# A change to a kernel

A Trainium2 kernel in Tile. Each change is traced through the code before it is run; then its result is given, and at the end why.

## The inputs

From the reference program:

~~~python
D_MODEL = 1024
BATCH = 1
SEQ = 512
DEPTH = 1
HEAD_DIM = 64
N_ATTN_HEADS = 8
N_HGRN_HEADS = 8
ATTN_WIDTH = N_ATTN_HEADS * HEAD_DIM
HGRN_WIDTH = N_HGRN_HEADS * HEAD_DIM
MIX_WIDTH = ATTN_WIDTH + HGRN_WIDTH
IN_PROJ_WIDTH = 3 * ATTN_WIDTH + 4 * HGRN_WIDTH
DILATED_CONFIGS = ((128, 1), (512, 4), (2048, 16))
ATTN_BLOCK = 128
HGRN_CHUNK = 32
N_GROUPS = 4
EXPERTS_PER_GROUP = 8
N_EXPERTS = N_GROUPS * EXPERTS_PER_GROUP
EXPERT_TOP_K = 2
D_EXPERT = 512
MOE_BLOCK = 128
EPS = 1e-6
DEPTH_2 = 2
GRID_W = 64
CTX_LEN = 256
N_EVEN = (DEPTH_2 + 1) // 2
N_ODD = DEPTH_2 // 2
D_FF = 4 * D_MODEL
N_MOD = 6
F32 = jnp.float32
MLA_HEADS = 8
MLA_NOPE = 64
MLA_ROPE = 32
MLA_V = 64
MLA_QK = MLA_NOPE + MLA_ROPE
MLA_Q_RANK = 3 * D_MODEL // 8
MLA_KV_RANK = D_MODEL // 4
ROPE_THETA = 10000.0
Q_BLOCK = 128
GLA_HEADS = 4
GLA_DK = 64
GLA_DV = 128
GLA_GATE_RANK = 16
GLA_GATE_NORM = 16.0
GLA_CHUNK = 64
GDN_HEADS = 8
GDN_DK = 64
GDN_DV = 128
GDN_CONV = 3
GDN_CHUNK = 64
def setup_inputs(seed=0):
    out = dict(first_inputs(seed))
    for name, value in second_inputs(seed + 1).items():
        if name != "x":
            out[name + "_2"] = value
    return out
def setup_inputs(seed=0):
    import zlib
    import numpy as np
    out = dict(_drawn_inputs(seed))
    spreads = {}
    factors = {'b_group': 4.838,
     'b_router': 4.939,
     'norm1_w_2': 2.678,
     'mla_q_norm_2': 8.0,
     'mla_w_uq_2': 3.189,
     'mla_kv_norm_2': 8.0,
     'gla_gate_bias_2': 8.0,
     'gla_o_norm_2': 7.632,
     'gdn_o_norm_2': 27.261,
     'norm2_w_2': 5.972}
    for name, (base, spread) in spreads.items():
        noise = np.random.default_rng([zlib.crc32(name.encode()), seed]).standard_normal(out[name].shape)
        drawn = base * np.exp(spread * noise) if base else spread * noise
        out[name] = jnp.asarray(drawn.astype(out[name].dtype))
    for name, factor in factors.items():
        out[name] = (out[name] * factor).astype(out[name].dtype)
    return out
~~~

## The kernel

This version passes the check below. Parts that the changes do not touch are left out, as marked.

~~~python
import math
from contextlib import ExitStack, contextmanager
import numpy as np
import concourse.bass as bass
import concourse.tile as tile
from concourse import mybir
F32 = mybir.dt.float32
F32R = mybir.dt.float32r
I32 = mybir.dt.int32
U32 = mybir.dt.uint32
AF = mybir.ActivationFunctionType
ALU = mybir.AluOpType
# ... lines 13 to 42 left out
def consts_moe():
# ... lines 44 to 49 left out
    c["first"] = r(np.concatenate([np.tile(8.0 - np.arange(4), 4), np.tile(8.0 - np.arange(8), 4)]))
# ... lines 51 to 86 left out
GROUPS = {"all": consts_all, "mix1": consts_mix1, "moe": consts_moe, "b2": consts_b2, "gdn": consts_gdn}
# ... lines 88 to 104 left out
class Ref:
    __slots__ = ("base", "d", "chain")
    def __init__(self, base, d, chain=()):
        self.base, self.d, self.chain = base, d, chain
    def __getitem__(self, k):
        return Ref(self.base, self.d[k], self.chain + (("__getitem__", (k,), {}),))
    def _do(self, f, a, k):
        return Ref(self.base, getattr(self.d, f)(*a, **k), self.chain + ((f, a, k),))
# ... lines 113 to 121 left out
    def real(self):
        r = self.base.make()
# ... lines 124 to 126 left out
    def region(self):
        row = self.base.row
        p0, f0 = divmod(self.d.offset, row)
        p1, f1 = p0, f0
        for st, n in self.d.ap:
            if st and st % row == 0:
                p1 += (n - 1) * (st // row)
            elif st > 0:
                f1 += (n - 1) * st
            elif st < 0:
                f0 += (n - 1) * st
        return p0, p1, f0, f1
class Base:
# ... lines 140 to 145 stand in the diff
        self.group = False
    def make(self):
        if self.t is None:
            self.t = self._make()
        return self.t
class Pool_:
    def __init__(self, rec, pool, psum=False):
        self.rec, self.pool, self.psum = rec, pool, psum
    def tile(self, shape, dtype, name=None, tag=None, bufs=1, padded_shape=None):
        k = dict(name=name, bufs=bufs)
        if tag is not None:
            k["tag"] = tag
        if padded_shape is not None:
            k["padded_shape"] = padded_shape
        row = int(np.prod(shape[1:]))
        key = (tuple(shape), dtype)
        d = self.rec.dummies.get(key)
        if d is None:
            d = self.rec.dummies[key] = self.rec.dummy.dram_tensor(f"d{len(self.rec.dummies)}", tuple(shape), dtype, kind="Internal").ap()
        tg = (id(self.pool), tag) if tag is not None else None
# ... lines 166 to 172 stand in the diff
    def __init__(self, rec, name):
        self.rec, self.name = rec, name
    def __getattr__(self, method):
        return lambda *a, **k: self.rec.call(self.name, method, a, k)
class Rec:
    ENG = ("tensor", "vector", "scalar", "gpsimd", "sync")
    def __init__(self, tc):
        import concourse.bacc as bacc
        self.tc, self.real = tc, tc.nc
        self.dummy = bacc.Bacc("TRN2", target_bir_lowering=False, num_devices=1)
        self.dummies = {}
# ... lines 184 to 189 stand in the diff
        b.t = ap
        return Ref(b, ap)
    def call(self, eng, method, a, k):
        if self.now:
            return self.emit(eng, method, a, k)
# ... lines 195 to 198 left out
        for n, v in k.items():
            if n in ("in_offset", "out_offset") and v is not None:
# ... lines 201 to 206 left out
        acc = eng == "tensor" and method == "matmul" and not (k.get("start") and k.get("stop"))
        if acc:
            out.base.group = True
        c, lat = self.cost(eng, method, a, k, out, reads)
        u = self.units[-1] if self.units else None
        if eng == "tensor" and u is not None and u.eng == "tensor" and u.key is out.base and u.cost < 3000:
            u.calls.append((eng, method, a, k))
            u.cost += c
# ... lines 215 to 221 stand in the diff
    def emit(self, eng, method, a, k):
        f = lambda v: v.real() if isinstance(v, Ref) else v
        kw = {}
        for n, v in k.items():
            if n in ("in_offset", "out_offset") and v is not None:
                v = bass.IndirectOffsetOnAxis(ap=v[0].real(), axis=v[1])
            kw[n] = f(v)
        return getattr(getattr(self.real, eng), method)(*[f(v) for v in a], **kw)
    def cost(self, eng, method, a, k, out, reads):
        n = int(np.prod(out.shape[1:])) if len(out.shape) > 1 else 1
        if eng == "tensor":
# ... lines 233 to 248 left out
        ps = out.base.psum or any(r.base.psum for r in reads)
        if eng == "vector":
# ... lines 251 to 257 left out
        if eng == "scalar":
# ... lines 259 to 264 left out
    def link(self):
        bases = []
        for u in self.units:
            u.pred, u.succ = {}, []
        for u in self.units:
            for ref, w in u.uses:
                b = ref.base
                if b.first is None:
                    b.first, b.acc = u.idx, []
                    bases.append(b)
                b.last = u.idx
                reg = ref.region()
                if b.group and u.eng == "tensor" and w:
                    reg = (reg[0], reg[1], 0, b.row)
                keep = []
                for v, r, vw in b.acc:
                    if v is not u and (w or vw) and r[0] <= reg[1] and reg[0] <= r[1] and r[2] <= reg[3] and reg[2] <= r[3]:
                        lat = 0.0 if v.eng == u.eng else (v.lat if vw else min(v.lat, LAT))
                        u.pred[v.idx] = max(u.pred.get(v.idx, 0.0), lat)
                    if not (w and v is not u and reg[0] <= r[0] and r[1] <= reg[1] and reg[2] <= r[2] and r[3] <= reg[3]):
                        keep.append((v, r, vw))
                b.acc = keep
                b.acc.append((u, reg, w))
        for u in self.units:
            u.refs = u.uses
            u.uses = {id(r.base): r.base for r, _ in u.uses if r.base.tag is not None}
            for b in u.uses.values():
                b.left += 1
# ... lines 293 to 299 stand in the diff
        U = self.units
        N = len(U)
        bases = self.link()
        tags = {}
        for b in bases:
            if b.tag is not None:
                bufs, prof = tags.setdefault(b.tag, (b.bufs, np.zeros(N + 1, np.int32)))
                prof[b.first:b.last + 1] += 1
        for t, (bufs, prof) in tags.items():
            if prof.max() > bufs:
                at = int(prof.argmax())
                names = sorted({b.name for b in bases if b.tag == t and b.first <= at <= b.last})
                raise ValueError(f"{t[1]}: {prof.max()} tiles of {bufs} in use: {names}")
        self.peak = {t[1]: (int(p.max()), n) for t, (n, p) in tags.items()}
        free = {t: [0.0] * bufs for t, (bufs, _) in tags.items()}
        eng = {e: 0.0 for e in self.ENG}
        wait = {e: [] for e in self.ENG}
        can = {e: [] for e in self.ENG}
        stuck = {t: [] for t in tags}
# ... lines 319 to 335 stand in the diff
                for t in {b.tag for b in new}:
                    k = sum(b.tag == t for b in new)
                    bufs, prof = tags[t]
                    if len(free[t]) < k or cur < u.idx and int(prof[cur:u.idx].max()) + k > bufs:
                        return None, t
                    at = max(at, heapq.nsmallest(k, free[t])[-1])
            return at, None
        while len(order) < N:
            best = None
            for e in self.ENG:
                w, c, now = wait[e], can[e], eng[e]
# ... lines 347 to 357 stand in the diff
                    p, i = heapq.heappop(c)
                    if done[i]:
                        continue
                    at, t = tiles(U[i])
                    if t is not None:
# ... lines 363 to 369 stand in the diff
                    if st <= now or len(put) >= 4:
# ... lines 371 to 376 stand in the diff
                for t in stuck:
                    for p, i in stuck[t]:
                        heapq.heappush(can[U[i].eng], (p, i))
                    stuck[t] = []
                if not any(can.values()):
                    raise ValueError("nothing can go on")
                st, t = tiles(U[cur])
                if t is not None:
                    raise ValueError(f"no tile for {U[cur].calls[0][:2]} of {t}")
                best = (max(st, eng[U[cur].eng], U[cur].ready), cur, U[cur].eng)
            st, i, e = best
            u = U[i]
            u.start = st
            end = st + u.cost
            eng[e] = end if e != "sync" else st + u.cost
            order.append(i)
            done[i] = 1
            old = cur
            for b in u.uses.values():
# ... lines 396 to 401 stand in the diff
                heapq.heappop(free[b.tag])
            while cur < N and done[cur]:
                cur += 1
            again = set()
            for b in u.uses.values():
# ... lines 407 to 412 stand in the diff
                    heapq.heappush(free[b.tag], b.end)
                    again.add(b.tag)
# ... lines 415 to 421 stand in the diff
                for _ in range(6):
                    if stuck[t]:
                        p, j = heapq.heappop(stuck[t])
                        heapq.heappush(can[U[j].eng], (p, j))
            for s, lat in u.succ:
                v = U[s]
# ... lines 428 to 434 stand in the diff
        if not self.units:
            return
        order = self.schedule()
        for i in order:
            for c in self.units[i].calls:
                self.emit(*c)
        for u in self.units:
            for ref, _ in u.refs:
                b = ref.base
                b.first, b.acc, b.group, b.left, b.end, b.live = None, [], False, 0, 0.0, False
                if not b.dram:
                    b.tag = None
        self.units = []
class Stream:
# ... lines 449 to 452 left out
    def t(self, w=None, dt=F32, name="t"):
        return self.sb.tile([P, w or self.T], dt, name=self.b.nm(name), tag="t", bufs=self.b.nt, padded_shape=[P, 512])
# ... lines 455 to 480 left out
    def mm3(self, out, ah, al, bh, bl, first, last, skip=False):
        mm = self.nc.tensor.matmul
        mm(out, ah, bh, start=first, stop=False, skip_group_check=skip)
        mm(out, ah, bl, start=False, stop=False, skip_group_check=skip)
        mm(out, al, bh, start=False, stop=last, skip_group_check=skip)
    def gemmT(self, units, xs, evict, k0=0, cols=256):
# ... lines 487 to 489 left out
        for u, W in enumerate(units):
# ... lines 491 to 493 left out
            else:
                pg = [self.pq()[:, :T] for _ in range(M)]
# ... lines 496 to 507 left out
    def gemmN(self, units, xs, evict):
        xh, xl = xs
        NB = self.T // P
        for u, W in enumerate(units):
            q = [self.pq() for _ in range(NB // 2)]
# ... lines 513 to 525 left out
    def rstds(self, groups, n, heads=1):
        nc, c, T = self.nc, self.c, self.T
        NB, G = T // P, len(groups)
        ps = self.pq()
        ind = c["ch64"] if heads == 2 else c["ones"][:, :1]
        w = NB * heads * G
        psv = ps[:, :w].rearrange("p (t g h) -> p t g h", t=NB, h=heads)
        for g, tiles in enumerate(groups):
            acc = [None, None]
            for k, x in enumerate(tiles):
                q = self.t(name="sq")
                nc.scalar.activation(q, x, AF.Square)
                i = k % 2
                if acc[i] is None:
                    acc[i] = q
                else:
                    (nc.gpsimd if i else nc.vector).tensor_add(acc[i], acc[i], q)
            acc = [a for a in acc if a is not None]
            for t in range(NB):
                for i, a in enumerate(acc):
                    nc.tensor.matmul(psv[:, t, g], a[:, t * P:(t + 1) * P], ind, start=i == 0, stop=i == len(acc) - 1)
        sm = self.sb.tile([P, 3, w], F32, name=self.b.nm("rs"), tag="rs", bufs=6, padded_shape=[P, 3, 32])
        r = self.newton(sm, ps[:, :w], n)
        rv = r.rearrange("p (t g h) -> p t g h", t=NB, h=heads)
        def spread(g):
            pb = self.pq()
            for h in range(heads):
                d = self.t(name="dg")
                nc.vector.tensor_mul(d.rearrange("p (t j) -> p t j", j=P), c["ident"][:, None, :].to_broadcast([P, NB, P]),
                                     rv[:, :, g, h:h + 1].to_broadcast([P, NB, P]))
                nc.tensor.matmul(pb[:, :T], c["ones"] if heads == 1 else c["half"][:, h * P:(h + 1) * P], d,
                                 start=h == 0, stop=h == heads - 1)
            return pb[:, :T]
        return spread
    def newton(self, sm, ss, n):
        nc = self.nc
        m, r, u = (sm[:, i] for i in range(3))
        nc.vector.tensor_scalar(m, ss, 1.0 / n, EPS, op0=ALU.mult, op1=ALU.add)
# ... lines 564 to 566 left out
        nc.vector.scalar_tensor_tensor(u, u, -0.5, r, op0=ALU.mult, op1=ALU.mult)
# ... lines 568 to 595 left out
class B:
# ... lines 597 to 603 left out
    def start(self):
        nc, tc = self.nc, self.tc
        e = self.es.enter_context
        pool = lambda name, **k: Pool_(nc, e(tc.tile_pool(name=name, bufs=1, **k)), "space" in k)
        self.cp, self.wp, self.ps = pool("cp"), pool("wp"), pool("ps", space=PSUM)
        nc.real.scalar.preload_act_table_set("natural_log_exp_and_others")
        self.c = {}
        self.consts(self.cp, "all")
        self.c["rst64"], self.c["rst64r"] = self.c["r64"][:, :512], self.c["r64"][:, 1:513]
# ... lines 613 to 627 left out
    def mixer1(self, s, out):
        nc, tc, I, c = self.nc, self.tc, self.I, self.c
        x = self.x_tiles("x", load="xT")
        self.consts(self.sb, "mix1")
        vv = s.sb.tile([P, 28], F32, name="m1vec")
        nc.sync.dma_start(vv, I["vec1"])
        g1, ga, gh_, gam = vv[:, 0:8], vv[:, 8:12], vv[:, 12:16], vv[:, 16:24]
        xs = s.norm(x, g1)
        lbt = s.sb.tile([P, 6, 4], F32, name="lbt")
        mx, e0, e1, lb, oml = (lbt[:, i] for i in range(5))
        nc.vector.tensor_max(mx, gam[:, 0:4], gam[:, 4:8])
        nc.vector.tensor_sub(e0, gam[:, 0:4], mx)
        nc.vector.tensor_sub(e1, gam[:, 4:8], mx)
        nc.scalar.activation(lbt[:, 1:3], lbt[:, 1:3], AF.Exp)
        nc.vector.tensor_add(mx, e0, e1)
        nc.vector.reciprocal(mx, mx)
        nc.vector.tensor_mul(lb, e0, mx)
        nc.vector.tensor_mul(oml, e1, mx)
        W = I["w_in"]
        hT, iN = s.blk(12, name="hT"), [s.t(512, name="iN") for _ in range(4)]
        s.gemmT([W[u] for u in range(6, 12)], xs, lambda m, p: (
            nc.vector.tensor_scalar(hT[m], p, -80.0, None, op0=ALU.max) if 4 <= m < 8 else s.copy(hT[m], p)))
        s.gemmN([W[12], W[13]], xs, lambda u, t, p: s.copy(iN[t][:, u * 256:(u + 1) * 256], p))
        mix = [None] * 8
        qkT, vN = self.x_tiles("qk"), [s.t(512, name="vN") for _ in range(4)]
        self.hgrn(s, hT, iN, lb, oml, gh_, mix)
        s.gemmT([W[u] for u in range(0, 4)], xs, lambda m, p: s.copy(qkT[m], p))
        s.gemmN([W[4], W[5]], xs, lambda u, t, p: s.copy(vN[t][:, u * 256:(u + 1) * 256], p))
        self.attn1(s, qkT, vN, ga, mix)
        x = self.x_tiles("x", load="xT")
        mh = s.split_all(mix)
        s.gemmT([I["w_out"][u] for u in range(4)], mh, lambda m, p: nc.vector.tensor_add(x[m], x[m], p))
        out += x
    def attn1(self, s, qkT, vN, ga, mix):
        nc, tc, c = self.nc, self.tc, self.c
        ao = s.blk(4, name="ao")
        for hp in range(4):
            bias = [s.t(name="ab") for _ in range(2)]
            for a in range(2):
                h = 2 * hp + a
                nc.vector.scalar_tensor_tensor(bias[a], c["dist"], c["slope"][:, h:h + 1], c["logm"], op0=ALU.mult, op1=ALU.add)
            po = s.pq()
            for i in range(4):
                n = (i + 1) * P
                prs, pTs = [], []
                for a in range(2):
# ... lines 674 to 679 left out
                    nc.vector.tensor_tensor_reduce(pr[:, :n], ss[:, :n], bias[a][:, 512 - n:], 0.125, -3.0e38,
                                                   op0=ALU.add, op1=ALU.max, accum_out=sm[:, 0:1])
                    nc.vector.tensor_scalar(sm[:, 1:2], sm[:, 0:1], -1.0, None, op0=ALU.mult)
                    nc.scalar.activation(pr[:, :n], pr[:, :n], AF.Exp, bias=sm[:, 1:2], accum_out=sm[:, 2:3])
                    nc.vector.reciprocal(sm[:, 3:4], sm[:, 2:3])
                    nc.vector.tensor_scalar(pr[:, :n], pr[:, :n], sm[:, 3:4], None, op0=ALU.mult)
# ... lines 686 to 697 left out
        r = s.rstds([ao], 512)(0)
        for k in range(4):
            nc.vector.scalar_tensor_tensor(ao[k], ao[k], ga[:, k:k + 1], r, op0=ALU.mult, op1=ALU.mult)
            mix[k] = ao[k]
    def hgrn(self, s, hT, iN, lb, oml, gain, mix):
# ... lines 703 to 710 left out
        for p in range(4):
# ... lines 712 to 719 left out
            nc.vector.tensor_tensor_scan(b, c["rst32"], f, 0.0, ALU.mult, ALU.add)
# ... lines 721 to 732 left out
            nc.vector.scalar_tensor_tensor(ke, sn, oml[:, p:p + 1], ke, op0=ALU.mult, op1=ALU.mult)
            nc.vector.scalar_tensor_tensor(ki, sn, oml[:, p:p + 1], ki, op0=ALU.mult, op1=ALU.mult)
# ... lines 735 to 753 left out
            St = [s.t(name="S") for _ in range(2)]
# ... lines 755 to 757 left out
            for n in range(1, NCH - 1):
                nc.vector.scalar_tensor_tensor(S(n), S(n - 1), dec[:, n:n + 1], dSn(n), op0=ALU.mult, op1=ALU.add)
# ... lines 760 to 778 left out
                            nc.tensor.matmul(po[r:r + 64, n * C:(n + 1) * C], S(n - 1)[r:r + 64], q[r:r + 64, n * C:(n + 1) * C],
                                             start=False, stop=n == 4 * bk + 3)
            o = s.t(name="ho")
            nc.scalar.copy(o, po)
            rs = s.rstds([[o]], 64, heads=2)(0)
# ... lines 784 to 790 stand in the diff
    cp = b.sb
    b.consts(cp, "moe")
    gv = cp.tile([P, 8], F32, name="n2g")
    nc.sync.dma_start(gv, I["norm2_g"])
    wr = cp.tile([P, 8, 36], F32, name="wrt")
# ... lines 796 to 802 left out
    r = s.rstds([x], 1024)(0)
    h = s.blk(8, name="h2")
    for k in range(8):
        V.scalar_tensor_tensor(h[k], x[k], gv[:, k:k + 1], r, op0=ALU.mult, op1=ALU.mult)
# ... lines 807 to 810 left out
    V.tensor_scalar(lT[:36], pl[:36], br, None, op0=ALU.add)
# ... lines 812 to 815 left out
    def R(*shape, keep=False):
        n = int(np.prod(shape))
        if keep:
# ... lines 819 to 827 left out
        return a.rearrange(f"p ({' '.join(names)}) -> p {' '.join(names)}", **dict(zip(names, shape)))
# ... lines 829 to 848 left out
    f4 = c["first"][:, :16].rearrange("p (t g) -> p t g", t=4)
    f8 = c["first"][:, 16:48].rearrange("p (t j) -> p t j", t=4)
# ... lines 851 to 855 left out
    V.tensor_reduce(wg, d, AX.X, ALU.add)
# ... lines 857 to 861 left out
    V.tensor_reduce(sel, big4.rearrange("p t g j -> p t j g"), AX.X, ALU.add)
# ... lines 863 to 868 left out
    g1, g2, e2 = R(4, 1, keep=True), R(4, 1, keep=True), R(4, 1)
    V.tensor_sub(e2, m2, m1)
    nc.scalar.activation(e2, e2, AF.Exp)
    V.tensor_scalar(g1, e2, 1.0, None, op0=ALU.add)
# ... lines 873 to 891 left out
    nb, st, inc = R(32), R(32), R(32)
    cmp = R(32, 7)
    V.tensor_tensor(cmp, bc(cnt[:, :, None], [32, 7]), bc(c["th64"][:, None, :], [32, 7]), ALU.is_gt)
    V.tensor_reduce(nb, cmp, AX.X, ALU.add)
    one = R(32)
    V.memset(one, 1.0)
    V.tensor_tensor_scan(inc, one, nb, 0.0, ALU.mult, ALU.add)
    V.tensor_sub(st, inc, nb)
# ... lines 900 to 904 left out
    V.tensor_tensor(be, ib, bc(st[:, None, :], [16, 32]), ALU.is_ge)
# ... lines 906 to 908 left out
    V.tensor_reduce(bef, be, AX.X, ALU.add)
# ... lines 910 to 920 left out
    for i in range(2):
        rk, q, t1 = R(4, 1), R(4, 1), R(4, 32)
        V.tensor_mul(t1, E[i], prv)
        V.tensor_reduce(rk, t1, AX.X, ALU.add)
# ... lines 925 to 927 left out
        V.tensor_reduce(q, cm, AX.X, ALU.add)
        ps_, bl, ov = R(4, 1), R(4, 1), R(4, 1)
        V.tensor_scalar(ps_, q, 64.0, 64.0, op0=ALU.mult, op1=ALU.add)
        V.tensor_sub(ps_, rk, ps_)
        V.tensor_mul(t1, E[i], bc(st[:, None, :], [4, 32]))
        V.tensor_reduce(bl, t1, AX.X, ALU.add)
        V.tensor_scalar(ov, rk, 64.0, None, op0=ALU.is_ge)
        V.scalar_tensor_tensor(bl, bl, 1.0, q, op0=ALU.add, op1=ALU.add)
        V.tensor_mul(bl, bl, ov)
        V.tensor_scalar(bl, bl, -1.0, None, op0=ALU.add)
# ... lines 938 to 956 left out
    idx = cp.tile([P, 32], I32, name="idx")
    V.tensor_scalar(idx, ptab[:, :32], -1.0, None, op0=ALU.add)
    oix = cp.tile([P, 16, 2], I32, name="oix")
    V.tensor_scalar(oix[:64].rearrange("p b w -> p w b"), pov[:64, :32].rearrange("p (w b) -> p w b", w=2), -1.0, None, op0=ALU.add)
# ... lines 961 to 966 left out
    def expert(nq, xix, yix, wsel):
# ... lines 968 to 973 left out
        xT = [s.t(4 * n, name="xT").rearrange("p (k t) -> p k t", k=4) for _ in range(2)]
# ... lines 975 to 1003 left out
                                     start=k == 0, stop=k == 3)
        ys = m4("ys")
        for m in range(2):
            s.copy(ys[:n, m * 512:(m + 1) * 512], y[m][:n])
        nc.gpsimd.indirect_dma_start(out=yd[:, :], out_offset=(yix, 0), in_=ys[:n], in_offset=None, bounds_check=1023,
# ... lines 1009 to 1014 stand in the diff
    nv = real.values_load(nblk[0:1, 0:1].real(), min_val=0, max_val=15)
    with tc.For_i(0, nv) as i:
        et = s.small([1, 1], I32)
        nc.sync.dma_start(et, beD[bass.ds(i, 1), :])
# ... lines 1019 to 1022 left out
    nc.now = False
    real.scalar.preload_act_table_set("natural_log_exp_and_others")
    return yd, g1, g2
def combine(b, s, x, yd, g1, g2):
    nc, c = b.nc, b.c
    V = nc.vector
    z = []
    for t in range(4):
        for m in range(2):
            y = [s.t(512, name="yy") for _ in range(2)]
            for k in range(2):
                nc.sync.dma_start(y[k], yd[t * 256:(t + 1) * 256].rearrange("(p k) d -> p k d", k=2)[:, k, m * 512:(m + 1) * 512])
            V.tensor_scalar(y[0], y[0], g1[:, t], None, op0=ALU.mult)
            V.scalar_tensor_tensor(y[0], y[1], g2[:, t], y[0], op0=ALU.mult, op1=ALU.add)
            z.append(y[0])
    for k in range(8):
        p = s.pq()
        for t in range(4):
            nc.tensor.transpose(p[:, t * P:(t + 1) * P], z[2 * t + k // 4][:, k % 4 * P:(k % 4 + 1) * P], c["ident"])
        V.tensor_add(x[k], x[k], p)
class Block2:
# ... lines 1044 to 1051 left out
    def ada(self, s, l):
        nc, b = self.nc, self.b
        cp = self.cp
        if l == 0:
            cc = self.v["cc"].rearrange("p (k s) -> p k s", s=2)
            sg = cp.tile([P, 8, 2], F32, name="adasg")
            nc.scalar.activation(sg, cc, AF.Exp, scale=-1.0)
            nc.vector.tensor_scalar(sg, sg, 1.0, None, op0=ALU.add)
            nc.vector.reciprocal(sg, sg)
            self.sc = cp.tile([P, 8, 32], F32, name="adasc")
            nc.gpsimd.memset(self.sc, 0.0)
            nc.vector.tensor_mul(self.sc[:, :, :2], sg, cc)
        mod = cp.tile([P, 48, 2], F32, name=f"mod{l}")
        W = self.I["ada_w"]
        for n in range(12):
            pp = b.pq()
            for h in range(4):
                w = b.wp.tile([P, 1024], F32, name=b.nm("aw"), tag="raw", bufs=3)
                nc.sync.dma_start(w, W[l, n, h])
                for k in range(2):
                    j = 2 * (h % 2) + k
                    nc.tensor.matmul(pp[32 * j:32 * j + 32], self.sc[:, 2 * h + k], w[:, k * 512:(k + 1) * 512],
                                     start=h < 2, stop=h >= 2)
            r = s.t(512, name="ar")
            nc.scalar.copy(r, pp)
            pm = b.pq()
            for m in range(4):
                nc.tensor.matmul(pm[:, 2 * m:2 * m + 2], r[:, m * P:(m + 1) * P], self.c["adasel"], start=True, stop=True)
            bias = self.v["ada_b"][:, 48 * l + 4 * n:48 * l + 4 * n + 4]
            nc.vector.tensor_add(mod[:, 4 * n:4 * n + 4], pm[:, :8].rearrange("p (m s) -> p m s", s=2),
                                 bias[:, :, None].to_broadcast([P, 4, 2]))
        g = cp.tile([P, 2, 8, 2], F32, name=f"gain{l}")
        for i, nm in enumerate(("norm1", "norm2")):
            w = self.v[nm][:, 8 * l:8 * l + 8][:, :, None].to_broadcast([P, 8, 2])
            nc.vector.scalar_tensor_tensor(g[:, i], mod[:, 8 + 24 * i:16 + 24 * i], 1.0, w, op0=ALU.add, op1=ALU.mult)
        for st in range(2):
            q = {"g1": g[:, 0, :, st], "g2": g[:, 1, :, st]}
            for nm, o in (("s1", 0), ("gate1", 16), ("s2", 24), ("gate2", 40)):
                q[nm] = mod[:, o:o + 8, st]
            self.mods[l, st] = q
# ... lines 1092 to 1095 left out
    def add_gated(self, x, gate):
        return lambda m, p: self.nc.vector.scalar_tensor_tensor(x[m], p, gate[:, m:m + 1], x[m], op0=ALU.mult, op1=ALU.add)
    def mlp(self, s, l, st, x):
        nc, I = self.nc, self.I
        W1, W2 = I["mlp_w1"], I["mlp_w2"]
        mod = self.mods[l, st]
        xs = s.norm(x, mod["g2"], shift=mod["s2"])
        NP = s.parts
        n = 32 // NP
        k4 = n // 4
        def down(hf, hs):
            return s.gemmT([W2[l, u, hf * k4:(hf + 1) * k4] for u in range(4)], hs, self.add_gated(x, mod["gate2"]))
        last = None
        for hf in range(NP):
            hh, hl = s.blk(n, F32R, "hh"), s.blk(n, F32R, "hl")
            def ev(m, p):
                r = s.t(name="rl")
                nc.scalar.activation(r, p, AF.Relu)
                nc.gpsimd.tensor_mul(r, r, r)
                s.split(hh[m], hl[m], r)
            s.gemmT([W1[l, u] for u in range(hf * n // 2, (hf + 1) * n // 2)], xs, ev)
            if last is not None:
                down(*last)
            last = hf, (hh, hl)
        down(*last)
    def even(self, s, x, st, keep):
        nc, tc, I = self.nc, self.tc, self.I
        NB = s.T // P
        mod = self.mods[0, st]
        W = I["even_w_in"]
        xs = s.norm(x, mod["g1"], shift=mod["s1"])
        cqk = s.blk(6, name="cqk")
        s.gemmT([W[u] for u in range(3)], xs, lambda m, p: s.copy(cqk[m], p))
        gqk = s.blk(4, name="gqk")
        s.gemmT([W[u] for u in range(3, 5)], xs, lambda m, p: s.copy(gqk[m], p))
        gv = [s.t(512, name="gv") for _ in range(NB)]
        s.gemmN([W[7], W[8]], xs, lambda u, t, p: s.copy(gv[t][:, u * 256:(u + 1) * 256], p))
        gg = s.blk(4, name="gg")
        s.gemmT([W[u] for u in range(5, 7)], xs, lambda m, p: s.copy(gg[m], p))
        kx = s.t(name="kx")
        nc.gpsimd.tensor_copy(kx[:96], cqk[5][:96])
        ao, go = [None] * 4, [None] * 4
        init, final = None, None
        stt = s.t(512, name="gst").rearrange("p (z v) -> p z v", z=4)
        if st:
            keep["k"] = nc.dram(tc.dram_tile([P, 8, 256], F32, name="keepk"))
            keep["v"] = nc.dram(tc.dram_tile([P, 2, 512], F32, name="keepv"))
            keep["s"] = nc.dram(tc.dram_tile([P, 4, P], F32, name="keeps"))
            final = stt
        else:
            nc.sync.dma_start(stt, keep["s"][:, :, :])
            init = stt
        gla = self.gla(s, gqk, gv, gg, kx, init, final, go)
        gla
        if st:
            nc.sync.dma_start(keep["s"][:, :, :], stt)
        self.mla(s, cqk, kx, ao, st, keep)
        xs = s.split_all(ao + go)
        s.gemmT([I["even_w_out"][u] for u in range(4)], xs, self.add_gated(x, mod["gate1"]))
    def mla(self, s, cqk, kx, ao, st, keep):
# ... lines 1156 to 1159 left out
        sc = 96 ** -0.5
# ... lines 1161 to 1180 left out
        for grp in range(2):
# ... lines 1182 to 1203 left out
            for j in range(2):
                hp = 2 * grp + j
                for hf in range(T // 256):
# ... lines 1207 to 1210 left out
                    for a in range(2):
# ... lines 1212 to 1227 left out
                        V.tensor_scalar(m, m, -sc, None, op0=ALU.mult)
# ... lines 1229 to 1231 left out
                        for i in range(2):
                            nc.scalar.activation(pbv[:, i], s2v[:, i], AF.Exp, bias=m[:, i:i + 1], scale=sc,
                                                 accum_out=r[:, i:i + 1])
                        if lat:
                            for i in range(2):
                                pa.append(s.t(512, name="pa"))
                                nc.scalar.activation(pa[i], ss[i], AF.Exp, bias=m[:, i:i + 1], scale=sc,
# ... lines 1239 to 1242 left out
                        for i in range(2 if lat else 0):
                            V.tensor_scalar(pa[i], pa[i], r[:, i:i + 1], None, op0=ALU.mult)
                        pr.append([(pa[i], pbv[:, i]) if lat else (pbv[:, i],) for i in range(2)])
                    blocks = [(0, kb, vN[kb]) for kb in range(NB)]
                    if lat:
                        blocks += [(1, kb, vc[kb]) for kb in range(2)]
                    for n, (part, kb, vv) in enumerate(blocks):
                        tp = s.pq()
                        for a in range(2):
                            for i in range(2):
                                PE.transpose(tp[:, (2 * a + i) * P:(2 * a + i + 1) * P], pr[a][i][part][:, kb * P:(kb + 1) * P],
# ... lines 1254 to 1261 left out
    def gla(self, s, gqk, gv, gg, kx, init, final, go):
# ... lines 1263 to 1266 left out
        for p in range(2):
            po = [s.pq() for _ in range(2)]
            for z in range(2):
# ... lines 1270 to 1275 left out
                V.tensor_scalar(b, pz[:, :T], bias, 0.0, op0=ALU.add, op1=ALU.min)
# ... lines 1277 to 1279 left out
                if z == 0:
                    V.tensor_tensor_scan(b, c["rst64"][:, :T], t, 0.0, ALU.mult, ALU.add)
                else:
                    V.tensor_tensor_scan(b[:, ::-1], c["rst64r"][:, :T][:, ::-1], t[:, ::-1], 0.0, ALU.mult, ALU.add)
# ... lines 1284 to 1295 left out
                V.scalar_tensor_tensor(qd, gqk[p], 0.125, qd, op0=ALU.mult, op1=ALU.mult)
# ... lines 1297 to 1302 left out
                dS = [s.pq() for _ in range(2)]
# ... lines 1304 to 1310 left out
                St = [s.t(512, name="gS") for _ in range(NC // 4)]
                S = lambda n: St[n // 4][:, (n % 4) * P:(n % 4 + 1) * P]
                order = list(range(NC)) if z == 0 else list(range(NC - 1, -1, -1))
                if init is None:
# ... lines 1315 to 1317 left out
                for i, n in enumerate(order):
                    if i + 1 < NC:
                        out = S(order[i + 1])
                    elif final is not None:
                        out = final[:, 2 * z + p]
                    else:
                        break
                    V.scalar_tensor_tensor(out, S(n), dec[:, n:n + 1], dS[n % 2][:, n // 2 * P:(n // 2 + 1) * P],
                                           op0=ALU.mult, op1=ALU.add)
# ... lines 1327 to 1350 left out
            rs = s.rstds([[o[0]], [o[1]]], 128)
            for h in range(2):
                hh = 2 * p + h
                V.scalar_tensor_tensor(o[h], o[h], v["glan"], rs(h), op0=ALU.mult, op1=ALU.mult)
                self.silu(s, gg[hh])
                V.tensor_mul(o[h], o[h], gg[hh])
    def conv(self, y, p, i):
        nc = self.nc
        w = [self.v["conv"][:, 16 * t + i:16 * t + i + 1] for t in range(3)]
# ... lines 1360 to 1366 stand in the diff
        full = st == 0
        mod = self.mods[1, st]
        W = I["gdn_w_in"]
        xs = s.norm(x, mod["g1"], shift=mod["s1"])
        lab = s.t(name="lab")
        def ev_ab(m, p):
# ... lines 1373 to 1375 left out
            V.tensor_scalar(u[:64], p[:64], sg, bs, op0=ALU.mult, op1=ALU.add)
            nc.scalar.activation(t[:64], t[:64], AF.Exp, scale=-1.0)
            nc.scalar.activation(t[:64], t[:64], AF.Ln, bias=1.0)
            V.scalar_tensor_tensor(t[:64], u[:64], 0.0, t[:64], op0=ALU.max, op1=ALU.add)
            na = s.small([64, 1])
            nc.scalar.activation(na, v["alog"][:64], AF.Exp)
            V.tensor_scalar(lab[:64], t[:64], na, -1.0, op0=ALU.mult, op1=ALU.mult)
# ... lines 1383 to 1388 left out
        la, beta, g, keg, bg, _ = (gt[:, i] for i in range(6))
        ptv = pt[:, :NB * 64].rearrange("p (t e) -> p t e", e=64)
        V.tensor_copy(la, ptv[:, :, :16])
        nc.scalar.activation(beta, ptv[:, :, 32:48], AF.Exp)
# ... lines 1393 to 1403 left out
        V.tensor_mul(bg, beta, g)
# ... lines 1405 to 1419 left out
        rs = s.rstds([[t] for t in kT], 1, heads=2)
        for m in range(4):
            V.tensor_mul(kT[m], kT[m], rs(m))
        kN = [s.t(512, name="kN") for _ in range(NB)]
# ... lines 1424 to 1456 left out
        def inverse(bk, d):
# ... lines 1458 to 1465 left out
            nc.gpsimd.tensor_mul(A, A, b3(beta[:, bk, 8 * d:8 * d + 8]))
# ... lines 1467 to 1488 left out
        vd = nc.dram(self.tc.dram_tile([NB, P, 1024], F32, name=f"gdnv{st}"))
        gd_ = nc.dram(self.tc.dram_tile([8, P, 512], F32, name="gdng")) if full else None
        def queries():
# ... lines 1492 to 1494 left out
            rs = s.rstds([[t] for t in qT], 1, heads=2)
            for m in range(4):
                V.scalar_tensor_tensor(qT[m], qT[m], 0.125, rs(m), op0=ALU.mult, op1=ALU.mult)
# ... lines 1498 to 1511 left out
        def gates():
            for u in range(8, 12):
                gg = [s.t(name="gg") for _ in range(2)]
                s.gemmT([W[u]], xs, lambda m, p: s.copy(gg[m], p))
                for m in range(2):
                    sg = s.t(name="sg")
                    s.sigm(sg, gg[m])
                    V.scalar_tensor_tensor(gg[m], gg[m], v["gdnn"], sg, op0=ALU.mult, op1=ALU.mult)
                    nc.sync.dma_start(gd_.rearrange("n p (h i) -> p h n i", i=64)[:, 2 * (u - 8) + m], gg[m].rearrange("p (n i) -> p n i", i=64))
        if full:
            qT, QK = s.blk(4, name="qT"), []
            queries()
            values()
# ... lines 1525 to 1530 stand in the diff
                nc.sync.dma_start(S[j], sd[:, 4 * j:4 * j + 4])
            else:
                nc.gpsimd.memset(S[j], 0.0)
        qx = qkx = o = None
        if full:
            gT = [s.t(name="gT") for _ in range(2)]
            V.tensor_tensor_scan(gT[0][:16], c["rst64"][:16, :T], lab[:16], 0.0, ALU.mult, ALU.add)
            V.tensor_tensor_scan(gT[1][:16, ::-1], c["rst64r"][:16, :T][:, ::-1], lab[:16, ::-1], 0.0, ALU.mult, ALU.add)
            hs = [s.t(512, name="hs").rearrange("p (q h j) -> p q h j", q=4, h=2) for _ in range(2)]
# ... lines 1540 to 1542 left out
            qx, qkx = ([[s.t(512, name="qx").rearrange("p (h i) -> p h i", i=P) for _ in range(2)] for _ in range(2)] for _ in range(2))
# ... lines 1544 to 1547 left out
            o = [t3("o") for _ in range(NC)]
        def operands(m, d):
# ... lines 1550 to 1558 left out
            for j in range(2):
# ... lines 1560 to 1562 left out
                V.tensor_mul(av, av, b3(beta[:, bd, 8 * d + 4 * j:8 * d + 4 * j + 4], P))
# ... lines 1564 to 1591 left out
        def outputs(n):
            if n == NB - 1 or xs[0][0] is None:
                for i in range(2):
                    if xs[i][0] is None:
# ... lines 1596 to 1615 left out
        def steps():
            nonlocal S
            for m in range(NB):
                U = [operands(m, d) for d in range(2)]
                for e in range(2):
# ... lines 1621 to 1626 left out
                    for h in range(8):
                        for d in range(2):
                            TT, vb, kbg, ke = U[d]
                            PE.matmul(pw[hd[d], h * 64:(h + 1) * 64], kbg[rw[d], h], TT[rw[d], h], start=True, stop=True)
                    V.tensor_copy(flat(wT), pw)
                    for j in range(2):
                        pu = s.pq()
                        for i in range(4):
                            for d in range(2):
                                TT, vb, kbg, ke = U[d]
# ... lines 1637 to 1641 left out
                    for j in range(2):
# ... lines 1643 to 1651 left out
                        if not (full and last):
                            ps = s.pq()
                            for i in range(4):
                                for d in range(2):
                                    PE.matmul(ps[hd[d], i * P:(i + 1) * P], U[d][3][rw[d], 4 * j + i], uv[rw[d], i], start=True, stop=True)
# ... lines 1657 to 1675 left out
        if not full:
            for j in range(2):
                nc.sync.dma_start(sd[:, 4 * j:4 * j + 4], S[j])
            return
        s.gemmT([I["gdn_w_out"][u] for u in range(4)], xs, self.add_gated(x, mod["gate1"]))
_V = [("norm1", 16), ("norm2", 16), ("qn", 3), ("kvn", 2), ("gbias", 4), ("glan", 1), ("gdnn", 1), ("final", 8), ("normf", 8),
# ... lines 1682 to 1708 left out
def prep2(inp):
# ... lines 1710 to 1716 left out
    v["glan"], v["gdnn"], v["final"] = fm(g("gla_o_norm")[0]), fm(g("gdn_o_norm")[0]), fm(g("final_norm"))
    v["normf"] = fm(np.asarray(inp["norm_f_g"]))
# ... lines 1719 to 1734 left out
    r["ctxT"] = np.ascontiguousarray(g("ctx")[0].T.reshape(8, P, 256).transpose(1, 0, 2))
# ... lines 1736 to 1752 left out
    ab = np.zeros((1024, P), np.float32)
    ab[:, :16], ab[:, 32:48] = w[:, 3072:3088], w[:, 3088:3104]
    r["gdn_w_ab"] = wtile(ab, cols=P)[0]
    r["gdn_w_out"] = wtile(g("gdn_w_out")[0])
    return r
# ... lines 1758 to 1763 stand in the diff
        sd = nc.dram(tc.dram_tile([P, 8, P], F32, name="gdnS"))
        keep, x = {}, []
        xc = b.x_tiles("xc", b.cp, 256, "ctxT")
# ... lines 1767 to 1796 stand in the diff
    r.update(prep1(inp))
    r.update(prep_moe(inp))
    r.update(prep2(inp))
    return {k: np.ascontiguousarray(np.asarray(v, dtype=np.float32)) for k, v in r.items()}
def kernel(**inputs):
# ... lines 1802 to 1814 left out
~~~

## The check

Each version is built for the chip and then run in the instruction-level simulator with its race detector on. The run must end, and the outputs must be finite and agree with the reference within bounds. A version can fail by a data race, a semaphore race, a deadlock, NaN or inf, wrong values, a read of memory that it has not written, or a refusal by the build. The simulator fills memory that was never written with NaN and refuses most reads of bytes that still belong to an earlier tile. Tile gives a tile its slot at its first write; tiles of one tag take their slots in the order in which the code first writes them, while other ready work may be reordered; a deadlock over slots is found when the kernel is built.

## Change 1, to the kernel above

~~~diff
--- before.py
+++ after.py
@@ -140,6 +140,7 @@
     def __init__(self, make, row, tag=None, bufs=0, psum=False, dram=False, name=""):
         self._make, self.row, self.tag, self.bufs, self.psum, self.dram, self.name = make, row, tag, bufs, psum, dram, name
         self.t = None
+        self.cap = name.rstrip("0123456789")
         self.first = self.last = None
         self.left, self.start, self.end, self.live = 0, 0.0, 0.0, False
         self.acc = []
@@ -166,7 +167,7 @@
         b = Base(lambda: self.pool.tile(list(shape), dtype, **k), row, tg, bufs, self.psum, name=name)
         return Ref(b, d)
 class Unit:
-    __slots__ = ("eng", "calls", "cost", "lat", "pred", "succ", "uses", "prio", "npred", "ready", "start", "key", "idx", "refs")
+    __slots__ = ("eng", "calls", "cost", "lat", "pred", "succ", "uses", "prio", "npred", "ready", "start", "key", "idx", "refs", "ph", "rank")
 LAT = 200.0
 DMA_LAT = 2000.0
 class Eng:
@@ -184,6 +185,7 @@
         for e in self.ENG:
             setattr(self, e, Eng(self, e))
         self.units, self.bases = [], []
+        self.phase, self.rank, self.beta, self.caps = None, 0, 1.0, {}
         self.now = False
     def dram(self, ap):
         b = Base(None, 1 << 60, dram=True)
@@ -215,7 +217,7 @@
         else:
             u = Unit()
             u.eng, u.calls, u.cost, u.lat = eng, [(eng, method, a, k)], c, lat
-            u.key, u.idx = out.base, len(self.units)
+            u.key, u.idx, u.ph, u.rank = out.base, len(self.units), self.phase, self.rank
             u.uses = []
             self.units.append(u)
         u.uses += [(r, False) for r in reads] + [(w, True) for w in writes]
@@ -293,7 +295,12 @@
             for v, lat in u.pred.items():
                 self.units[v].succ.append((u.idx, lat))
         for u in reversed(self.units):
-            u.prio = u.cost + max([lat + self.units[s].prio for s, lat in u.succ], default=0.0)
+            u.prio = u.cost + max([lat + self.units[s].prio for s, lat in u.succ if self.units[s].rank == u.rank], default=0.0)
+        seq = 0.0
+        for u in self.units:
+            if u.eng == "tensor":
+                seq += u.cost
+            u.prio = (u.rank, seq - self.beta * u.prio)
         return bases
     def schedule(self):
         import heapq
@@ -319,17 +326,20 @@
         done = bytearray(N)
         order = []
         held = set()
+        caps = dict(self.caps)
         cur = 0
         for u in U:
             u.npred, u.ready = len(u.pred), 0.0
             if not u.npred:
-                heapq.heappush(wait[u.eng], (0.0, -u.prio, u.idx))
+                heapq.heappush(wait[u.eng], (0.0, u.prio, u.idx))
         def tiles(u):
             at = max([b.start for b in u.uses.values() if b.live], default=0.0)
             new = [b for b in u.uses.values() if not b.live]
             for b in new:
                 bufs, prof = tags[b.tag]
                 if cur < b.first and int(prof[cur:b.first].max()) >= bufs or not free[b.tag]:
+                    return None, b.tag
+                if b.cap in caps and caps[b.cap] <= 0 and cur < b.first:
                     return None, b.tag
                 at = max(at, free[b.tag][0])
             if len(new) > 1:
@@ -347,11 +357,6 @@
                 while w and w[0][0] <= now:
                     _, p, i = heapq.heappop(w)
                     heapq.heappush(c, (p, i))
-                if not c and w:
-                    now = w[0][0]
-                    while w and w[0][0] <= now:
-                        _, p, i = heapq.heappop(w)
-                        heapq.heappush(c, (p, i))
                 put = []
                 pick = None
                 while c:
@@ -363,7 +368,7 @@
                         heapq.heappush(stuck[t], (p, i))
                         held.add(i)
                         continue
-                    st = max(now, at, U[i].ready)
+                    st = max(now, at)
                     put.append((p, i))
                     if pick is None or st < pick[0] - 1.0:
                         pick = (st, i)
@@ -371,6 +376,15 @@
                         break
                 for x in put:
                     heapq.heappush(c, x)
+                while pick is None and w:
+                    r, p, i = heapq.heappop(w)
+                    at, t = tiles(U[i])
+                    if t is not None:
+                        heapq.heappush(stuck[t], (p, i))
+                        held.add(i)
+                        continue
+                    pick = (max(r, at), i)
+                    heapq.heappush(c, (p, i))
                 if pick is not None and (best is None or pick[0] < best[0]):
                     best = (pick[0], pick[1], e)
             if best is None:
@@ -396,6 +410,8 @@
                 if b.live:
                     continue
                 b.live, b.start = True, st
+                if b.cap in caps:
+                    caps[b.cap] -= 1
                 _, prof = tags[b.tag]
                 if cur < b.first:
                     prof[cur:b.first] += 1
@@ -407,6 +423,8 @@
                 b.left -= 1
                 b.end = max(b.end, end + (u.lat if e == "sync" else LAT))
                 if b.left == 0:
+                    if b.cap in caps:
+                        caps[b.cap] += 1
                     _, prof = tags[b.tag]
                     if cur <= b.last:
                         prof[cur:b.last + 1] -= 1
@@ -415,7 +433,7 @@
             if cur != old:
                 if cur in held:
                     held.discard(cur)
-                    heapq.heappush(can[U[cur].eng], (-U[cur].prio, cur))
+                    heapq.heappush(can[U[cur].eng], (U[cur].prio, cur))
                 if cur // 16 != old // 16:
                     again |= set(stuck)
             for t in again:
@@ -428,7 +446,7 @@
                 v.ready = max(v.ready, end + lat)
                 v.npred -= 1
                 if not v.npred:
-                    heapq.heappush(wait[v.eng], (v.ready, -v.prio, s))
+                    heapq.heappush(wait[v.eng], (v.ready, v.prio, s))
         self.length = max(u.start + u.cost for u in U)
         return sorted(order, key=lambda i: (U[i].start, i))
     def flush(self):
@@ -784,7 +802,7 @@
             nc.vector.scalar_tensor_tensor(o, o, gain[:, p:p + 1], rs, op0=ALU.mult, op1=ALU.mult)
             nc.gpsimd.tensor_mul(o, o, g)
             mix[4 + p] = o
-def moe(b, s, x):
+def moe(b, s, x, fill):
     nc, tc, c, I = b.nc, b.tc, b.c, b.I
     T = 512
     V = nc.vector
@@ -1009,6 +1027,7 @@
                                      oob_is_err=False)
     for j in range(16):
         expert(2, idx[:, j:j + 1], idx[:, 16 + j:17 + j], lambda W, q, ch: W[2 * j + q, ch])
+    fill()
     nc.flush()
     nc.now = True
     real = nc.real
@@ -1360,7 +1379,7 @@
         nc.scalar.activation(y, p, AF.Copy, scale=w[1])
         nc.vector.scalar_tensor_tensor(y[:, 1:], p[:, :-1], w[0], y[:, 1:], op0=ALU.mult, op1=ALU.add)
         nc.vector.scalar_tensor_tensor(y[:, :-1], p[:, 1:], w[2], y[:, :-1], op0=ALU.mult, op1=ALU.add)
-    def odd(self, s, x, st, sd):
+    def odd(self, s, x, st, sd, before=None):
         nc, c, I, v = self.nc, self.c, self.I, self.v
         V, PE = nc.vector, nc.tensor
         T, NB, NC = s.T, s.T // P, s.T // 64
@@ -1525,6 +1544,8 @@
             gates()
         else:
             values()
+        if before is not None:
+            before()
         S = [s.t(512, name="S").rearrange("p (h v) -> p h v", v=P) for _ in range(2)]
         for j in range(2):
             if full:
@@ -1758,6 +1779,12 @@
 def program(tc, I, out):
     b = B(tc, I, {})
     nc = b.nc
+    def part(name, rank, f, *a, **k):
+        old = nc.phase, nc.rank
+        nc.phase, nc.rank = name, rank
+        r = f(*a, **k)
+        nc.phase, nc.rank = old
+        return r
     with b.es:
         b.start()
         bb = Block2(b)
@@ -1767,30 +1794,36 @@
         with tc.tile_pool(name="pA", bufs=1) as pool:
             b.sb, b.nt = Pool_(nc, pool), 53
             s, sc = Stream(b, 512), Stream(b, 256)
-            b.mixer1(s, x)
-            bb.ada(s, 0)
-            bb.ada(s, 1)
-            bb.even(sc, xc, 1, keep)
-            y = moe(b, s, x)
+            part("mix1", 0, b.mixer1, s, x)
+            def fill():
+                part("ada0", 10, bb.ada, s, 0)
+                part("evenC", 11, bb.even, sc, xc, 1, keep)
+                part("ada1", 12, bb.ada, s, 1)
+            y = part("moe", 1, moe, b, s, x, fill)
         with tc.tile_pool(name="pB", bufs=1) as pool:
             b.sb, b.nt = Pool_(nc, pool), 60
             b.consts(b.sb, "gdn")
             s, sc = Stream(b, 512), Stream(b, 256)
-            combine(b, s, x, *y)
-            r = s.rstds([x], 1024)(0)
-            for k in range(8):
-                nc.vector.scalar_tensor_tensor(x[k], x[k], bb.v["normf"][:, k:k + 1], r, op0=ALU.mult, op1=ALU.mult)
-            bb.even(s, x, 0, keep)
-            bb.mlp(sc, 0, 1, xc)
-            bb.mlp(s, 0, 0, x)
-            bb.odd(sc, xc, 1, sd)
-            bb.odd(s, x, 0, sd)
-            bb.mlp(s, 1, 0, x)
-            r = s.rstds([x], 1024)(0)
-            for k in range(8):
-                y = s.t(name="y")
-                nc.vector.scalar_tensor_tensor(y, x[k], bb.v["final"][:, k:k + 1], r, op0=ALU.mult, op1=ALU.mult)
-                nc.sync.dma_start(out[:, k], y)
+            def start():
+                combine(b, s, x, *y)
+                r = s.rstds([x], 1024)(0)
+                for k in range(8):
+                    nc.vector.scalar_tensor_tensor(x[k], x[k], bb.v["normf"][:, k:k + 1], r, op0=ALU.mult, op1=ALU.mult)
+            def ctx():
+                part("mlpC", 10, bb.mlp, sc, 0, 1, xc)
+                part("oddC", 11, bb.odd, sc, xc, 1, sd)
+            def end():
+                r = s.rstds([x], 1024)(0)
+                for k in range(8):
+                    y = s.t(name="y")
+                    nc.vector.scalar_tensor_tensor(y, x[k], bb.v["final"][:, k:k + 1], r, op0=ALU.mult, op1=ALU.mult)
+                    nc.sync.dma_start(out[:, k], y)
+            part("comb", 0, start)
+            part("evenL", 1, bb.even, s, x, 0, keep)
+            part("mlp0", 2, bb.mlp, s, 0, 0, x)
+            part("oddL", 3, bb.odd, s, x, 0, sd, ctx)
+            part("mlp1", 4, bb.mlp, s, 1, 0, x)
+            part("end", 5, end)
             nc.flush()
 def arrays(inp):
     r = {"const_" + g: v for g, (v, _) in PACKED.items()}
~~~

### Trace

1. Hunks in order.
 - `Base`: adds `self.cap`, derived from the name.
 - `Unit`: two more slots, `ph` and `rank`.
 - `Rec.__init__`: `phase`, `rank`, `beta = 1.0`, `caps = {}`.
 - `call`: stores phase and rank on a unit.
 - `link`: the priority becomes a tuple `(rank, seq - beta * prio)`.
 - `schedule`: a local copy of caps; the sign of the priority flips; `tiles` gains a cap test.
 - Scheduler loop: the `if not c and w` block goes; `st = max(now, at, U[i].ready)` becomes `st = max(now, at)`; a new `while pick is None and w` loop is added.
 - Cap counting on allocation and release; two further sign flips.
 - `moe` takes `fill` and calls it before `nc.flush()`.
 - `odd` takes `before`, called after `values()`.
 - `program`: `part` wrappers, a new recording order, closures `fill`, `start`, `ctx`, `end`.
 - No shape, bank or semaphore is named; tag "t" (53 and 60 slots) sees a new order of tiles.

2. `self.cap = name.rstrip("0123456789")`. Does every base have a string name? The DRAM base uses the default `""`. `Pool_.tile` passes `name=name`, whose default is `None`, and `None.rstrip` would raise. Every tile call that is printed gives a name (`m1vec`, `lbt`, `idx`, `yy`). The bodies of `small` and `pq` are left out, so this stays undecided there.

3. Caps. `self.caps` is `{}` and no printed line fills it, so `b.cap in caps` is false everywhere. The cap test, the decrement and the increment do nothing. Closed by `caps = dict(self.caps)`.

4. Priorities. Old heaps held `-u.prio`; new ones hold `u.prio`, a tuple with the smaller first. All printed pushes are changed alike: `wait` twice, and `can[U[cur].eng]` once; the stuck lists carry the popped `p`. In the reversed loop `self.units[s].prio` is still a number, since successors are later units visited earlier and the tuples are built only afterwards. Types agree.

5. Recording order in `program`. `ada(s, 0)` runs before `even(sc, xc, 1, keep)`, which reads `self.mods[0, st]`; `ada(s, 1)` uses `self.sc` made at `l == 0`. `keep["k"]`, `keep["v"]`, `keep["s"]` are set in the `st=1` call, inside `fill`, before `evenL` in the second pool. `ctx` runs `mlpC` and then `oddC`, inside `oddL` after its `values()`. `oddL` reads `sd` in the loop after `before()`, so the write of `sd` is recorded first. In `start`, `y` is the enclosing variable; `end` has its own local `y`. Names and dataflow close.

6. Tiles of tag "t" at `fill`. Could more than 53 be live in recorded order? The bodies that hold `moe` tiles across the experts are partly left out, so the total cannot be formed. A shortage would raise from `if prof.max() > bufs`.

7. Now the start times. A unit enters `wait` with `v.ready` once its last predecessor has been scheduled; `ready` is that predecessor's end plus a latency. In the old loop a unit could enter `can` before its ready time when `c` was empty (`now = w[0][0]`), but `st = max(now, at, U[i].ready)` bounded it. The new loop pops `r, p, i` from `w`, sets `pick = (max(r, at), i)`, and executes `heapq.heappush(c, (p, i))`. The unit is then in `can` with `r > now`, and it has left `wait`.

8. Question: what is its start if another engine wins that round? `eng[e]` is unchanged, because only the winner gets `eng[e] = end`. In the next round the unit is popped from `c`, and `st = max(now, at)` omits `ready`. So the stored r is lost. Could `at` stand in for it? `tiles` takes the maximum of `b.start` over live bases in `u.uses`, and `link` keeps only `if r.base.tag is not None`. For an untagged tile `at` contributes 0.0. For a tagged tile it gives the start of its first use, not of the last write.

9. By hand, in `mixer1`. `vv = s.sb.tile([P, 28], F32, name="m1vec")` and `lbt` have no tag. `nc.sync.dma_start(vv, I["vec1"])` is recorded after the first loads of `x` and of constants. Take a sync issue at time d > 0. Then `tensor_max(mx, gam[:, 0:4], gam[:, 4:8])` becomes eligible with ready = d + cost + a DMA latency (`DMA_LAT = 2000.0`), so about d + 2000 or more.
 - Round 1: the vector engine at `now = n` < d has nothing ready; the unit leaves `wait`, pick = (about d + 2000, i), pushed on `c`. Sync has another load that can start earlier, so sync is best.
 - Round 2: the unit is in `c`; `uses` is empty, `at = 0.0`; st = max(n, 0) = n, less than d. It wins and `u.start = n`.
 The same can recur when an engine with nothing ready lags behind the engine that feeds it. A middle case is tagged and in place: in `mlp`, `activation(r, p, AF.Relu)`, `gpsimd.tensor_mul(r, r, r)`, then the split reads r. The split's `at` is only as late as the start of the Relu, so a split on an engine behind gpsimd can be given a start before the multiply.

10. Does the recorded list order save it? `order.append(i)` is dependency-correct, since eligibility needs `npred` zero. But the function returns `sorted(order, key=lambda i: (U[i].start, i))`. A consumer at n sorts ahead of its producer at d; the index breaks only ties. `flush` then emits in that order: `for i in order: ... self.emit(*c)`.

11. Does Tile restore the order? Tile derives dependencies from the order in which instructions are traced. A read traced before the tile's write has no earlier writer to depend on, and the later DMA becomes a write after a read. Nothing else in the emission refers back to `pred`. So the vector read of `vv` has no written bytes behind it, and the tile has not yet been given a slot by a first write.

12. Correction to step 9: a lucky case exists. If the first load starts at 0 and its reader at 0, the index tie keeps them right; a tagged weight tile is also protected by `b.start` against its first write. But the loads are many, sync starts them one after another, and constants and vectors are untagged (`m1vec`, `n2g`, `wrt`). An engine idle at a low `now` meets the case early. That the vector engine is always ahead of every such load is not credible, since its early work itself waits on loads.

13. Remaining: stuck units are also pushed back to `can` after being popped from `w` unready, which loses `ready` the same way. `nc.now = True` after the flush emits directly and is not affected.

14. Weighing. The recording order, caps and priorities close, apart from left-out bodies. The dropped `U[i].ready` together with the push of unready units breaks the emission order. The earliest consequence is a consumer of an untagged loaded tile traced before its load: a read of memory not yet written. Wrong values from in-place chains, and NaN downstream, would come after it. The forecast is an unwritten read; a builder refusal over the reversed order is the next likely form.

Verdict before the run: it reads memory that it has not written, or goes out of bounds (chance of passing: 7 in 100).

### Result

The version read memory that it had not written, or went out of bounds.

~~~text
RuntimeError: Attempt to read data for sbuf tensor m1vec_143 (id: 28) accessed memory that's uninitialized
~~~

## Trying a fix

Steps 8 to 11 found this, and step 13 its second route, the stuck lists. m1vec_143 (id: 28) is `vv`, untagged, read ahead of its DMA in the sorted order. Bounding `st` by `U[i].ready` covers every unit popped from `can`, whichever route put it there.

~~~diff
--- before.py
+++ after.py
@@ -369,5 +369,5 @@
                         held.add(i)
                         continue
-                    st = max(now, at)
+                    st = max(now, at, U[i].ready)
                     put.append((p, i))
                     if pick is None or st < pick[0] - 1.0:
~~~

Every start is now at least its predecessors' end plus latency: the `w` loop uses `max(r, at)`, the fallback already has `U[cur].ready`. The sorted order therefore keeps producers first. The failing version reached execution, so the `prof.max() > bufs` test, which ignores start times, already held for both pools. What remains is a slot deadlock at the build in the patched order, or a PSUM hazard under the new interleaving of `fill` and `ctx`; the first fault could have hidden the PSUM hazard. A pass is more likely. Chance of passing: 80 in 100.

The patched version passed the check.

The passing run confirms that bounding `st` by `U[i].ready` cures the fault, and that the recording order with `fill` and `ctx` passes the check; the patched version was not run on a chip. The patch takes back one line that the change had altered and adds no order beyond the predecessors' latencies. The ranks, the new priority and the `w` loop stay. The run does not isolate the stuck route of step 13.

## Why change 1 failed

Deciding rule, from the code and Tile: dependencies follow emission order, and `sorted(order, key=lambda i: (U[i].start, i))` makes the start times that order, so a start must include `ready`. The first kernel's `st = max(now, at, U[i].ready)` did so. That the reader is `tensor_max` is likely; the message names only the tensor. A chip would be harmed too: the reader has no wait on the load and would use whatever bytes lie there (not run).

The trace in hindsight. Steps 8 to 10 decided it and hold for `vv`: they follow the popped unit into the round where r is lost, to the tensor of the message, and through the sort.

Step 7 is loose on one point: by `v.ready = max(v.ready, end + lat)`, `ready` is the maximum over all predecessors, not the last one's end plus a latency. Step 9's side case in `mlp` is loose too: `tiles` also counts `free[b.tag][0]` for a tagged tile that is not yet live, so a split that first writes such a tile can have an `at` later than the start of the Relu. Step 12's "not credible" was a guess about clocks; the result fits it, though the message names no engine. Step 11's remark about the slot is neither shown nor refuted by the message.

The doubts of step 2 (a `None` name) and step 6 (more than 53 tiles) rested on left-out bodies. The patched version passed with the names and the recording order unchanged, so neither raises. The in-place chains of step 9 and the stuck units of step 13 share the cause, and the patched version's `U[i].ready` bounds both.

To carry over. When a list scheduler's change lets not-yet-ready units into the ready heap, check that every later start time still includes the unit's ready time, above all where the emitted order is a sort by start and untagged tiles add no bound of their own.
